# A change to a kernel

A Trainium2 kernel in Tile. Each change is traced through the code before it is run; then its result is given, and at the end why.

## The inputs

From the reference program:

~~~python
D_MODEL = 1024
BATCH = 1
SEQ = 256
DEPTH = 2
N_MIXERS = 4
EPS = 1e-6
F32 = jnp.float32
OUT_SCALE = 0.5
A_HEADS = 4
A_DQK = 128
A_DV = 256
A_CHUNK = 64
A_IN = 2 * A_HEADS * A_DQK + 2 * A_HEADS * A_DV + 2 * A_HEADS
B_HEADS = 8
B_DH = 128
B_BLOCK = 256
B_TOPK = 3
B_QBLOCK = 128
ROPE_THETA = 500000.0
ROPE_DIMS = B_DH // 4
B_IN = 3 * B_HEADS * B_DH
C_HEADS = 4
C_DK = D_MODEL // C_HEADS
C_DV = 2 * C_DK
C_CHUNK = 128
C_ROPE_THETA = 10000.0
C_IN = 2 * C_HEADS * C_DK + 2 * C_HEADS * C_DV
D_RNN = D_MODEL
D_BLOCKS = 4
D_BW = D_RNN // D_BLOCKS
D_CONV = 4
LRU_C = 8.0
D_FF = ((8 * D_MODEL // 3 + 255) // 256) * 256
N_LAYERS_A = len(range(0, DEPTH, N_MIXERS))
N_LAYERS_B = len(range(1, DEPTH, N_MIXERS))
N_LAYERS_C = len(range(2, DEPTH, N_MIXERS))
N_LAYERS_D = len(range(3, DEPTH, N_MIXERS))
kernel_name = 'interleaved_mlstm_moba_retention_rglru_trunk'
~~~

The reference program's inputs, by name, type and shape:

~~~text
x: float32 [1, 256, 1024]
positions: int32 [1, 256]
norm_mix: float32 [2, 1024]
norm_ffn: float32 [2, 1024]
ffn_w_in: float32 [2, 1024, 5632]
ffn_w_out: float32 [2, 2816, 1024]
a_w_in: float32 [1, 1024, 3080]
a_b_gates: float32 [1, 8]
a_g_out: float32 [1, 4, 256]
a_w_out: float32 [1, 1024, 1024]
b_w_in: float32 [1, 1024, 3072]
b_g_q: float32 [1, 128]
b_g_k: float32 [1, 128]
b_w_out: float32 [1, 1024, 1024]
c_w_in: float32 [0, 1024, 6144]
c_g_out: float32 [0, 4, 512]
c_w_out: float32 [0, 2048, 1024]
d_w_in: float32 [0, 1024, 2048]
d_conv_w: float32 [0, 4, 1024]
d_conv_b: float32 [0, 1024]
d_w_gates: float32 [0, 4, 256, 512]
d_b_gates: float32 [0, 4, 512]
d_lru: float32 [0, 1024]
d_w_out: float32 [0, 1024, 1024]
~~~

## The kernel

This version passes the check below. Parts that the changes do not touch are left out, as marked.

~~~python
import heapq
import math
from contextlib import ExitStack
import numpy as np
import concourse.bass as bass
import concourse.tile as tile
from concourse import mybir
from concourse._compat import with_exitstack
F32 = mybir.dt.float32
F16 = mybir.dt.float16
BF16 = mybir.dt.bfloat16
I32 = mybir.dt.int32
AF = mybir.ActivationFunctionType
ALU = mybir.AluOpType
AX = mybir.AxisListType
PSUM = bass.MemoryType.PSUM
P = 128
D = 1024
KD = D // P
S = 256
NT = S // P
EPS = 1e-6
BIG = -1.0e30
WS = 2048.0
AS = 16.0
HS = 1.0 / 4.0
PS = AS * WS
A_H, A_DK, A_DV = 4, 128, 256
A_SQ, A_SV = A_H * A_DK, A_H * A_DV
B_H, B_DH = 8, 128
ROPE_HALF = 16
ROPE_THETA = 500000.0
D_FF = 2816
NFF = D_FF // P
PSC = 1024.0
PA = 16.0
KS = 16.0
A_SCALE = PA * A_DK ** -0.5 / (AS * AS)
DL = {
    "norm": 0.24, "warm": 10, "warm2": 1, "cs": 5.1, "cm": 5.47,
    "mc": 43.69, "args": 13.6, "argn": 1.86, "head1": 2.09, "head0": 10, "headn": 1.87, "atta": 4.34, "zg": 7.18,
}
RAWBUFS, WBUFS = 5, 8
START = [
    ("square", 0), ("rms", 0), ("flip", 0, 0), ("flip", 0, 1), ("square", 1), ("gain",), ("rms", 1), ("uh", 0, 0),
    ("wl", 0), ("ul", 0, 0), ("v", 0, 0), ("flip", 1, 0), ("flip", 1, 1), ("wh", 3), ("wh", 1), ("wh", 2),
    ("wl", 1), ("uh", 1, 0), ("wl", 2), ("ul", 1, 0), ("v", 0, 1), ("v", 0, 2), ("wh", 6), ("v", 1, 0), ("wl", 3),
# ... lines 48 to 51 left out
class Pace:
    def __init__(self):
        self.now, self.jobs, self.n, self.busy, self.hook = 0.0, [], 0, False, None
        self.free = dict(ACT=0.0, DVE=0.0, POOL=0.0, DMA=0.0)
        self.input = self.end = 0.0
        self.chains, self.waiting = [], []
    def work(self, engine, us, lag=0.1):
        self.free[engine] = max(self.now, self.free[engine], self.input) + us
        self.end = self.free[engine] + lag
        if self.input:
            self.input = self.end
    def due(self, engine, us):
        return any(c.todo[0][0] == engine and c.ready < self.now + us for c in self.chains if c.todo)
    def when(self, test, fn):
        job = [0.0, 0, fn]
        self.waiting.append((test, job))
        return job
    def later(self, us, fn):
        job = [self.now + us, self.n, fn]
        self.n += 1
        heapq.heappush(self.jobs, job)
        return job
    def finish(self, job):
        if job[2] is not None:
            fn, job[2] = job[2], None
            busy, self.busy = self.busy, True
            fn()
            self.busy = busy
    def spend(self, us):
        self.now += us
        if self.busy:
            return
        if self.hook is not None:
            self.hook()
        for test, job in list(self.waiting):
            if job[2] is None or test():
                self.waiting.remove((test, job))
                self.finish(job)
        while self.jobs and self.jobs[0][0] <= self.now:
            self.finish(heapq.heappop(self.jobs))
class Chain:
    def __init__(self, pace, todo, lands=False):
        self.pace, self.todo, self.lands, self.ready = pace, list(todo), lands, pace.end
        pace.chains.append(self)
        self.arm()
    def arm(self):
        self.job = self.pace.later(self.ready - 0.3 - self.pace.now, self.step)
    def step(self):
        pace = self.pace
        fn = self.todo.pop(0)[1]
        pace.input = max(self.ready, pace.now)
        fn()
        self.ready, pace.input = pace.end, 0.0
        if self.todo:
            self.arm()
        else:
            pace.chains.remove(self)
    def finish(self):
        while self.todo:
            self.pace.finish(self.job)
    def through(self):
        return not self.todo and self.pace.now >= self.ready
class Engine:
    COST = dict(ACT=(0.14, 1270.0), DVE=(0.1, 960.0), POOL=(0.15, 440.0))
    def __init__(self, engine, name, pace):
        self.engine, self.name, self.pace = engine, name, pace
# ... lines 118 to 121 left out
        def run(*args, **kw):
            n = max(math.prod(x.shape[1:]) for x in list(args) + list(kw.values()) if hasattr(x, "shape"))
            a, b = self.COST[self.name]
            us = a + n / b + (0.1 if kw.get("accum_out") is not None else 0.0)
            if kw.get("op") == ALU.pow:
                us = 1.04
            self.pace.work(self.name, us)
            return fn(*args, **kw)
        return run
class Counted:
    def __init__(self, nc, pace):
        self.nc, self.vector, self.scalar, self.gpsimd = (
            nc, Engine(nc.vector, "DVE", pace), Engine(nc.scalar, "ACT", pace), Engine(nc.gpsimd, "POOL", pace))
    def __getattr__(self, name):
        return getattr(self.nc, name)
def in_queue_order(tc):
    last = {}
    for i in list(tc.nc.cur_bb.bb.instructions):
        if i.engine in last:
            tc.add_manual_dep(i, last[i.engine].name,
                              mybir.DependencyInfo(mybir.DependencyClass.NoSync, mybir.DependencyReason.DATA),
                              reason="queue order")
        last[i.engine] = i
@with_exitstack
def trunk(ctx: ExitStack, tc: tile.TileContext, a: dict, out: bass.AP):
    pace = Pace()
    nc = Counted(tc.nc, pace)
    const = ctx.enter_context(tc.tile_pool(name="const", bufs=1))
    wpool = ctx.enter_context(tc.tile_pool(name="wpool", bufs=1))
    act = ctx.enter_context(tc.tile_pool(name="act", bufs=2))
    small = ctx.enter_context(tc.tile_pool(name="small", bufs=4))
    px = ctx.enter_context(tc.tile_pool(name="px", bufs=4, space=PSUM))
    py = ctx.enter_context(tc.tile_pool(name="py", bufs=4, space=PSUM))
    def xbank(name):
        return px.tile([P, 512], F32, tag="x", name=name)
    def ybank(name):
        return py.tile([P, 512], F32, tag="y", name=name)
    def mm(dst, lhsT, rhs, start, stop):
        nc.tensor.matmul(dst, lhsT, rhs, start=start, stop=stop)
    wa, wb = a["a_w_in"][0], a["b_w_in"][0]
    VCOL, OCOL, GCOL = 2 * A_SQ, 2 * A_SQ + A_SV, 2 * A_SQ + 2 * A_SV
    SB = B_H * B_DH
    def k4(raw):
        return raw.rearrange("p (k n) -> p k n", k=4)
    def in_rows(w, col, half):
        rows = w[half * 512:(half + 1) * 512, col:col + 512].rearrange("(k p) n -> p k n", p=P)
        return lambda raw: [(k4(raw)[:, k, :], rows[:, k, :]) for k in range(4)]
    def ffn_rows(w, f, half):
        src = [w[half * 512:(half + 1) * 512, g * D_FF + f * 256:g * D_FF + (f + 1) * 256].rearrange("(k p) n -> p k n", p=P)
               for g in range(2)]
        return lambda raw: [(k4(raw)[:, 2 * k:2 * k + 2, g * 256:(g + 1) * 256], src[g][:, 2 * k:2 * k + 2, :])
                            for k in range(2) for g in range(2)]
    def out_rows(w, i):
        rows = w[i * 256:(i + 1) * 256, :].rearrange("(k p) n -> p k n", p=P)
        return lambda raw: [(raw[:, (2 * k + n) * 512:(2 * k + n + 1) * 512], rows[:, k, n * 512:(n + 1) * 512])
                            for k in range(2) for n in range(2)]
    specs = []
    for w, cols in ((wa, (VCOL, 0, A_SQ, VCOL + 512, OCOL, OCOL + 512)), (wb, [g * SB + i * 512 for i, g in
                    ((0, 0), (0, 1), (1, 0), (1, 1), (0, 2), (1, 2))])):
        l = 0 if w is wa else 1
        specs += [in_rows(w, c, half) for c in cols for half in range(2)]
        specs += [out_rows((a["a_w_out"], a["b_w_out"])[l][0], i) for i in range(KD // 2)]
        specs += [ffn_rows(a["ffn_w_in"][l], f, half) for f in range(NFF // 2) for half in range(2)]
        specs += [out_rows(a["ffn_w_out"][l], i) for i in range(NFF // 2)]
    class Weights:
        def __init__(self):
            self.raws, self.parts = [], []
            self.highs = self.lows = self.taken = self.freed = 0
            self.hold, self.owed, self.landed, self.split = False, 0, {}, {}
            self.quarters = []
        def load(self, whole=True):
            i = len(self.raws)
            raw = wpool.tile([P, 2048], F32, tag="raw", bufs=RAWBUFS, name=f"raw{i}")
            self.raws.append(raw)
            self.quarters += [(i, view, src) for view, src in specs[i](raw)]
            while whole and self.quarters:
                self.quarter()
        def quarter(self):
            i, view, src = self.quarters.pop(0)
            nc.sync.dma_start(view, src)
            pace.work("DMA", 0.73)
            self.landed[i] = pace.end + 2.2
        def half(self, n):
            return slice(n % 2 * 1024, (n % 2 + 1) * 1024)
        def high(self):
            i, sl = self.highs // 2, self.half(self.highs)
            if i == len(self.parts):
                self.parts.append([wpool.tile([P, 2048], F16, tag=f"w{x}", bufs=WBUFS, name=f"w{x}{i}") for x in "hl"])
            nc.scalar.activation(self.parts[i][0][:, sl], self.raws[i][:, sl], AF.Copy, scale=WS)
            self.split[self.highs] = pace.end
            self.highs += 1
        def low(self):
            i, sl = self.lows // 2, self.half(self.lows)
            h, l = self.parts[i]
            nc.vector.scalar_tensor_tensor(l[:, sl], self.raws[i][:, sl], WS, h[:, sl], op0=ALU.mult, op1=ALU.subtract)
            self.lows += 1
            self.owed += 1 - self.lows % 2
        def load_owed(self, whole=False):
            if self.owed and len(self.raws) < len(specs):
                self.load(whole)
                self.owed -= 1
        def loaded(self, i):
            return i < len(self.raws) and not any(q[0] <= i for q in self.quarters) and self.landed.get(i, 0.0) < pace.now + 0.3
        def ahead(self):
            for _ in range(2):
                if not self.quarters:
                    self.load_owed()
                if self.quarters and pace.free["DMA"] < pace.now + 0.5:
                    self.quarter()
            if self.hold:
                return
            lead = self.lows // 2 - self.taken
            near, room = (0.7, 0.35) if lead < 3 else (1.6, 0.2) if lead < 5 else (3.0, 0.0)
            if self.lows < self.highs and pace.free["DVE"] <= pace.now + room and self.split[self.lows] < pace.now + 0.3 \
                    and (lead < 2 or not pace.due("DVE", near)):
                self.low()
            if self.highs < 2 * (self.freed + WBUFS) and pace.free["ACT"] <= pace.now + room \
                    and self.loaded(self.highs // 2) and (lead < 2 or not pace.due("ACT", near)):
                self.high()
        def take(self, n):
            while self.lows < 2 * (self.taken + n):
                if len(self.raws) < self.lows // 2 + 2:
                    self.load_owed(True)
                while self.quarters and self.quarters[0][0] <= self.lows // 2:
                    self.quarter()
                if self.lows == self.highs:
                    self.high()
                self.low()
            res = self.parts[self.taken:self.taken + n]
            self.taken += n
            return res
        def take_k(self, n, k):
            ps = [(h.rearrange("p (k n) -> p k n", k=k), l.rearrange("p (k n) -> p k n", k=k)) for h, l in self.take(n)]
            return [(h[:, j, :], l[:, j, :]) for h, l in ps for j in range(k)]
        def free(self, n):
            self.freed += n
    ws = Weights()
    ident = const.tile([P, P], F32, name="ident")
# ... lines 260 to 262 left out
    rows_mix = const.tile([KD, P], F32, name="rows_mix")
    zero16 = act.tile([P, 1024], F16, tag="n16", bufs=2, name="zero16")[:, 0:512]
    nc.vector.memset(zero16, 0.0)
    zerob = const.tile([P, P], BF16, name="zerob")
    nc.gpsimd.memset(zerob, 0.0)
    mhalf = const.tile([P, 8], F32, name="mhalf")
    nc.vector.memset(mhalf, -0.5)
    hres = [const.tile([P, D], F32, name=f"x{t}") for t in range(NT)]
# ... lines 271 to 274 left out
    for half in range(2):
        raw = wpool.tile([P, 2048], F32, tag="raw", bufs=RAWBUFS, name=f"raw{half}")
# ... lines 277 to 282 left out
    for _ in range(RAWBUFS - 2):
        ws.load()
    warm = ybank("warm")
    for _ in range(DL['warm']):
        mm(warm, zero16[:, 0:P], zero16, True, True)
    def gain_cols(name, rows, n):
        b = ybank(name)
        nc.tensor.transpose(b[:, 0:n], rows[0:n, :], ident[0:n, 0:n])
        cols = const.tile([P, n], F32, name=f"cols_{name}")
        return b, cols
    def bcast_row(dst, src, n):
        nc.gpsimd.dma_start(dst, bass.AP(tensor=src.tensor, offset=src.offset, ap=[[0, P], [1, n]]))
    def new_u(name):
        both = act.tile([P, KD, 2, S], F16, tag="u16", bufs=1, name=f"u16_{name}")
        return both[:, :, 0, :], both[:, :, 1, :], both
    def square_half(t, n, ss):
        junk = act.tile([P, 512], F32, tag="junk", bufs=1, name="junk")
        nc.scalar.activation(junk, hres[t][:, n * 512:(n + 1) * 512], AF.Square, accum_out=ss[:, n:n + 1])
    def residual_half(t, n, bank, scale, ss=None):
        sl = slice(n * 512, (n + 1) * 512)
        nc.vector.scalar_tensor_tensor(hres[t][:, sl], bank, scale, hres[t][:, sl], op0=ALU.mult, op1=ALU.add)
        if ss is not None:
            square_half(t, n, ss)
    def new_ss(t):
        return small.tile([P, 2], F32, name="ss")
    def rms_factor(ss):
        s1 = small.tile([P, 1], F32, name="s1")
        nc.vector.tensor_scalar(s1, ss[:, 0:1], ss[:, 1:2], D * EPS, op0=ALU.add, op1=ALU.add)
        r = small.tile([P, 1], F32, name="r")
        nc.gpsimd.tensor_tensor(r, s1, mhalf[:, 0:1], op=ALU.pow)
        return r
    def rms(name, t, ss, engine):
        r = rms_factor(ss)
        un = act.tile([P, D], F32, tag="u", name=f"u_{name}")
        for j in range(2):
            sl = slice(j * 512, (j + 1) * 512)
            engine.tensor_scalar(un[:, sl], hres[t][:, sl], r, 1.0, op0=ALU.mult, op1=ALU.mult)
        return un
    def gain_row(src):
        grow = act.tile([P, D], F32, tag="grow", bufs=1, name="grow")
        bcast_row(grow, src, D)
        return grow
    def norm(name, t, ss, grow, u):
        r = rms_factor(ss)
        un = act.tile([P, D], F32, tag="u", name=f"u_{name}{t}")
        c = math.sqrt(D) * AS
        def rest():
            for j in range(2):
                sl = slice(j * 512, (j + 1) * 512)
                v = un[:, sl].rearrange("p (k n) -> p k n", k=4)
                n16 = new16()
                h, l = (n16.rearrange("p (k x s) -> p k x s", k=4, x=2)[:, :, x, :] for x in range(2))
                nc.scalar.activation(h, v, AF.Copy, scale=c)
                nc.vector.scalar_tensor_tensor(l, v, c, h, op0=ALU.mult, op1=ALU.subtract)
                flip16(u[2][:, 4 * j:4 * j + 4, :, t * P:(t + 1) * P].rearrange("p k x s -> p (k x) s"),
                       n16)
        for j in range(2):
            sl = slice(j * 512, (j + 1) * 512)
            nc.vector.scalar_tensor_tensor(un[:, sl], hres[t][:, sl], r, grow[:, sl], op0=ALU.mult, op1=ALU.mult)
        return pace.later(DL['norm'], rest)
    def transpose4(pt, src):
        for i in range(4):
            nc.tensor.transpose(pt[:, i * P:(i + 1) * P], src[:, i * P:(i + 1) * P], ident)
        pace.spend(0.44)
    def split_cols(dh, dl, pt, gcols, k0, t, part):
        sl = slice(t * P, (t + 1) * P)
        for i in range(4):
            src, g, h = pt[:, i * P:(i + 1) * P], gcols[:, k0 + i:k0 + i + 1], dh[:, k0 + i, sl]
            if part == "uh":
                nc.scalar.activation(h, src, AF.Copy, scale=g)
            else:
                nc.vector.scalar_tensor_tensor(dl[:, k0 + i, sl], src, g, h, op0=ALU.mult, op1=ALU.subtract)
    def flip16(dst, src):
        nc.sync.dma_start(dst, src, transpose=True)
        pace.work("DMA", 1.9, 1.3)
    def new16():
        return act.tile([P, 1024], F16, tag="n16", bufs=2, name="n16")
    def parts16(dst, src, engine):
        nc.scalar.activation(dst[:, 0, :], src, AF.Copy)
        engine.tensor_tensor(dst[:, 1, :], src, dst[:, 0, :], op=ALU.subtract)
    def two_parts(dst, src, scale):
        nc.scalar.activation(dst[0], src, AF.Copy, scale=scale)
        nc.vector.scalar_tensor_tensor(dst[1], src, scale, dst[0], op0=ALU.mult, op1=ALU.subtract)
    def proj_tok(dst, u, w, t, ks=range(KD)):
        uh, ul, _ = u
        sl = slice(t * P, (t + 1) * P)
        n = dst.shape[-1]
        for k in ks:
            wh, wl = w[k]
            mm(dst, uh[:, k, sl], wh, k == 0, False)
            mm(dst, uh[:, k, sl], wl, False, False)
            mm(dst, ul[:, k, sl], wh, False, k == KD - 1)
            pace.spend(3 * (n / 2400 + 0.0025))
    def acc_chunk(banks, yh, yl, w, t, first, last, ns=(0, 1)):
        wh, wl = w
        sl = slice(t * P, (t + 1) * P)
        for lhs, rhs, s0, s1 in ((yh, wh, first, False), (yh, wl, False, False), (yl, wh, False, last)):
            for n in ns:
                mm(banks[n], lhs[:, sl], rhs[:, n * 512:(n + 1) * 512], s0, s1)
        pace.spend(0.647 * len(ns))
    u = new_u("a")
    for half in range(2):
        h = wpool.tile([P, 2048], F16, tag="wh", bufs=WBUFS, name=f"wh{half}")
        l = wpool.tile([P, 2048], F16, tag="wl", bufs=WBUFS, name=f"wl{half}")
        ws.parts.append((h, l))
    ws.highs = ws.lows = 4
    w = ws.take_k(2, 4)
    bv0 = [xbank(f"av0{t}") for t in range(NT)]
    def split_chunk(k, op):
        raw = k4(ws.raws[k // 4])[:, k % 4, :]
        if op == "wh":
            nc.scalar.activation(w[k][0], raw, AF.Copy, scale=WS)
        else:
            nc.vector.scalar_tensor_tensor(w[k][1], raw, WS, w[k][0], op0=ALU.mult, op1=ALU.subtract)
    ss = [new_ss(t) for t in range(NT)]
# ... lines 398 to 401 left out
    for _ in range(DL['warm2']):
        mm(warm, zero16[:, 0:P], zero16, True, True)
    un, pts = {}, {}
# ... lines 405 to 429 left out
    pool_a = tc.tile_pool(name="pa", bufs=1)
    pa = pool_a.__enter__()
    gr = pa.tile([P, KD, 8], F32, name="gr")
    nc.gpsimd.dma_start(gr, wa[:, GCOL:].rearrange("(k p) n -> p k n", p=P))
    bgate = pa.tile([P, 8], F32, name="bgate")
    bcast_row(bgate, a["a_b_gates"][0], 8)
    triu = pa.tile([P, P], F32, name="triu")
    ones = pa.tile([P, P], F32, name="ones")
# ... lines 438 to 440 left out
    gout = pa.tile([P, A_SV], F32, name="gout")
    bcast_row(gout, a["a_g_out"][0], A_SV)
    neg_st = pa.tile([P, P], BF16, name="neg_st")
    nc.gpsimd.affine_select(out=neg_st, in_=zerob, pattern=[[1, P]], compare_op=ALU.is_ge, fill=BIG,
                            base=0, channel_multiplier=-1)
    neg_ts = const.tile([P, P], BF16, name="neg_ts")
    nc.gpsimd.affine_select(out=neg_ts, in_=zerob, pattern=[[-1, P]], compare_op=ALU.is_ge, fill=BIG,
                            base=0, channel_multiplier=1)
    identb = const.tile([P, P], BF16, name="identb")
    nc.gpsimd.tensor_copy(identb, ident)
    sel = pa.tile([96, A_H, P], BF16, name="sel")
    m3 = pa.tile([96, S], BF16, name="m3")
# ... lines 453 to 457 left out
    zrow = pa.tile([A_H, S], F32, name="zrow")
    nc.gpsimd.memset(zrow, 0.0)
    va = [pa.tile([P, NT, A_SV], F16, name=f"va{x}") for x in "hl"]
    ones16 = pa.tile([P, 1], F16, name="ones16")
    nc.gpsimd.memset(ones16, 1.0 / PA)
    posi = const.tile([P, NT], I32, name="posi")
    nc.gpsimd.dma_start(posi, a["positions"].rearrange("b (t p) -> p (b t)", p=P))
    gqk = const.tile([P, 2, B_DH], F32, name="gqk")
    bcast_row(gqk[:, 0, :], a["b_g_q"][0], B_DH)
    bcast_row(gqk[:, 1, :], a["b_g_k"][0], B_DH)
    def v_evac(i, t, b):
        two_parts([x[:, t, i * 512:(i + 1) * 512] for x in va], b, 1.0 / WS)
    for t in range(NT):
        v_evac(0, t, bv0[t])
    gh = pa.tile([P, KD, 8], F16, name="gh")
    gl = pa.tile([P, KD, 8], F16, name="gl")
    gate = pa.tile([P, NT, 8], F32, name="gate")
    def g4(name):
        return pa.tile([P, NT, A_H], F32, name=name)
# ... lines 477 to 494 left out
    def cumsum(lf):
        pf = ybank("pf")
        mm(pf[:, 0:A_H], triu, lf[:, 0, :], True, True)
        mm(pf[:, A_H:2 * A_H], ones, lf[:, 0, :], True, False)
        mm(pf[:, A_H:2 * A_H], triu, lf[:, 1, :], False, True)
        nc.vector.tensor_copy(fcum, pf[:, 0:2 * A_H].rearrange("p (t h) -> p t h", t=NT))
        nc.vector.tensor_tensor(acol, gi, fcum, op=ALU.subtract)
    mrow = []
    def cummax():
# ... lines 504 to 506 left out
        m, r1 = (pa.tile([A_H, S], F32, name=n) for n in ("mrow", "mrest"))
        part = pa.tile([A_H, S], BF16, name="part")
# ... lines 509 to 515 left out
    def maxcol():
        pm = ybank("pm")
        for t in range(NT):
            nc.tensor.transpose(pm[:, t * A_H:(t + 1) * A_H], mrow[0][:, t * P:(t + 1) * P], ident[0:A_H, 0:A_H])
        nc.vector.tensor_tensor(mcol, fcum, pm[:, 0:2 * A_H].rearrange("p (t h) -> p t h", t=NT), op=ALU.add)
        nc.scalar.activation(em, mcol, AF.Exp, scale=-1.0)
    wt = pa.tile([P, A_H, 384], F32, name="wt")
    def decay(h):
        b = ybank(f"arg{h}")
        mm(b[:, 0:256], sel[:, h, :], m3, True, False)
        mm(b[:, 0:128], identb, neg_st, False, True)
        mm(b[:, 256:384], sel[:, h, :], m3[:, P:], True, False)
        mm(b[:, 256:384], identb, neg_st, False, True)
        nc.scalar.activation(wt[:, h, 0:256], b[:, 0:256], AF.Exp, bias=acol[:, 0, h:h + 1])
        nc.scalar.activation(wt[:, h, 256:384], b[:, 256:384], AF.Exp, bias=acol[:, 1, h:h + 1])
        pace.spend(0.3)
    aT = [pa.tile([P, 2 * A_H, S], F16, name=f"{n}T") for n in "qk"]
    def qk_done(g, t, b):
        n16 = new16()
        two_parts([n16[:, x * 512:(x + 1) * 512] for x in range(2)], b, 1.0 / WS)
        flip16(aT[g][:, :, t * P:(t + 1) * P], n16)
# ... lines 537 to 552 left out
    zg = pa.tile([P, NT, A_SV], F32, name="zg")
    def scores(h):
        for job in (cs, cm, mc, args[h]):
# ... lines 556 to 562 left out
        pt = pa.tile([P, 384], F32, tag="pt", bufs=2, name="pt")
        nc.vector.scalar_tensor_tensor(pt, b[:, 0:384], A_SCALE, wt[:, h, :], op0=ALU.mult, op1=ALU.mult)
        p16 = pa.tile([P, 2, 384], F16, tag="p16", bufs=2, name="p16")
        parts16(p16, pt, nc.vector)
        return p16
    def attend_a(h, pt):
        nb = ybank(f"num{h}")
        den = xbank(f"den{h}")
        sl = slice(h * A_DV, (h + 1) * A_DV)
# ... lines 572 to 584 left out
        ssq = small.tile([P, NT], F32, name="ssq")
        for t in range(NT):
            junk = act.tile([P, 512], F32, tag="junk", bufs=1, name="junk")
            nc.scalar.activation(junk[:, :A_DV], nb[:, t * A_DV:(t + 1) * A_DV], AF.Square, accum_out=ssq[:, t:t + 1])
        dm = small.tile([P, NT], F32, name="dm")
        nc.vector.scalar_tensor_tensor(dm, den[:, 0:NT], -1.0, em[:, :, h], op0=ALU.mult, op1=ALU.max)
        nc.vector.tensor_tensor(dm, den[:, 0:NT], dm, op=ALU.max)
        rd = small.tile([P, NT], F32, name="rd")
        nc.vector.reciprocal(rd, dm)
        q1 = small.tile([P, NT], F32, name="q1")
# ... lines 595 to 598 left out
        cc = small.tile([P, NT], F32, name="cc")
        nc.gpsimd.tensor_tensor(cc, q1, rd, op=ALU.mult)
        def scale():
            for t in range(NT):
                sl = slice(h * A_DV, (h + 1) * A_DV)
                nc.vector.scalar_tensor_tensor(zg[:, t, sl], nb[:, t * A_DV:(t + 1) * A_DV], cc[:, t:t + 1], gout[:, sl],
                                               op0=ALU.mult, op1=ALU.mult)
        zjobs[h] = pace.later(DL['zg'], scale)
    ajobs, zjobs, sjobs = {}, {}, {}
    def head(h):
        pt = scores(h)
        ajobs[h] = pace.later(DL['atta'], lambda: attend_a(h, pt))
    for i in range(2):
        if i == 1:
            w = ws.take_k(2, 4)
            for t in range(NT):
                b = xbank(f"av1{t}")
# ... lines 616 to 618 left out
        for h in (2 * i, 2 * i + 1):
            sjobs[h] = pace.later(DL[f'head{i}'] + DL['headn'] * (h % 2), lambda h=h: head(h))
    yT = pa.tile([P, 2, KD, S], F16, name="yT")
    yjobs = {}
    def y_part(i, t, b):
        sg = pa.tile([P, 512], F32, tag="sg", bufs=2, name=f"sg{i}{t}")
        nc.scalar.activation(sg, b, AF.Sigmoid, scale=1.0 / PS)
        def gated():
            for h in (2 * i, 2 * i + 1):
                for jobs in (sjobs, ajobs, zjobs):
                    pace.finish(jobs[h])
            nc.vector.scalar_tensor_tensor(sg, sg, math.sqrt(A_DV) * AS, zg[:, t, i * 512:(i + 1) * 512],
                                           op0=ALU.mult, op1=ALU.mult)
        y16 = new16().rearrange("p (x n) -> p x n", x=2)
        def low():
            nc.vector.tensor_tensor(y16[:, 1, :], sg, y16[:, 0, :], op=ALU.subtract)
            flip16(yT[:, i, :, t * P:(t + 1) * P], y16.rearrange("p x n -> p (x n)"))
        yjobs[i, t] = Chain(pace, [("DVE", gated), ("ACT", lambda: nc.scalar.activation(y16[:, 0, :], sg, AF.Copy)), ("DVE", low)], True)
    for i in range(2):
        w = ws.take_k(2, 4)
        for t in range(NT):
            b = xbank(f"ao{i}{t}")
            proj_tok(b, u, w, t)
            y_part(i, t, b)
        ws.free(2)
    def out_proj(name, y, ready, u_next, grow):
        w = []
        banks = [[xbank(f"{name}o{t}{n}") for n in range(2)] for t in range(NT)]
        def part(t, ks, ns=(0, 1)):
            for k in ks:
                if len(w) <= k:
                    w.extend(ws.take_k(1, 2))
                ready(t, k)
                acc_chunk(banks[t], *y(k), w[k], t, k == 0, k == KD - 1, ns)
        half = KD // 2
        part(0, range(half))
        part(1, range(half), (0,))
        part(0, range(half, KD))
        ss = new_ss(0)
        for n in range(2):
            residual_half(0, n, banks[0][n], 1.0 / PS, ss)
        j0 = norm(name, 0, ss, grow, u_next)
        ss = new_ss(1)
        for n in range(2):
            part(1, range(half if n == 0 else 0, KD), (n,))
            ws.hold = True
            residual_half(1, n, banks[1][n], 1.0 / PS, ss)
        pace.finish(j0)
        ws.free(4)
        return norm(name, 1, ss, grow, u_next)
    def ready_a(t, k):
        yjobs[k // 4, t].finish()
    grow = gain_row(a["norm_ffn"][0])
    u = new_u("f0")
    j1 = out_proj("a", lambda k: (yT[:, k // 4, k % 4], yT[:, k // 4, 4 + k % 4]), ready_a, u, grow)
    pool_a.__exit__(None, None, None)
    def ffn(l, u, j1, u_next, grow, middle):
        pool_f = tc.tile_pool(name=f"pf{l}", bufs=1)
        pfp = pool_f.__enter__()
        hT = pfp.tile([P, NFF // 2, 4, S], F16, name=f"h{l}")
        def hid(k):
            return hT[:, k // 2, k % 2], hT[:, k // 2, 2 + k % 2]
        def hidden(f, t, w):
            b = (xbank, ybank)[t](f"gu{l}{f}{t}")
            proj_tok(b, u, w, t)
            sg = pfp.tile([P, 256], F32, tag="fsg", bufs=2, name=f"fsg{l}{f}{t}")
            nc.scalar.activation(sg, b[:, 0:256], AF.Silu, scale=1.0 / PS)
            hf = pfp.tile([P, 256], F32, tag="fh", bufs=4, name=f"fh{l}{f}{t}")
            h16 = new16()[:, 0:512]
            h2 = h16.rearrange("p (x n) -> p x n", x=2)
            def prod():
                nc.vector.scalar_tensor_tensor(hf, b[:, 256:512], HS / PS, sg, op0=ALU.mult, op1=ALU.mult)
            def low():
                nc.vector.tensor_tensor(h2[:, 1, :], hf, h2[:, 0, :], op=ALU.subtract)
                flip16(hT[:, f, :, t * P:(t + 1) * P], h16)
            hjobs[f, t] = Chain(pace, [("DVE", prod), ("ACT", lambda: nc.scalar.activation(h2[:, 0, :], hf, AF.Copy)), ("DVE", low)])
        hjobs = {}
        w = [ws.take_k(2, 4) for _ in range(2)]
        for t in range(NT):
            if t == 1:
                pace.finish(j1)
                ws.hold = False
            for f in range(2):
                hidden(f, t, w[f])
                if t == 1:
                    ws.free(2)
        for f in range(2, NFF // 2):
            w = ws.take_k(2, 4)
            for t in range(NT):
                hidden(f, t, w)
            ws.free(2)
            if f == 2 and middle is not None:
                middle()
        banks = [[xbank(f"f{l}o{t}{n}") for n in range(2)] for t in range(NT)]
        npc, tail = NFF // 2, 4
        for i in range(npc - tail):
            w = ws.take_k(1, 2)
            for j in range(2):
                k = 2 * i + j
                for t in range(NT):
                    hjobs[k // 2, t].finish()
                    acc_chunk(banks[t], *hid(k), w[j], t, k == 0, False)
            ws.free(1)
        w = ws.take_k(tail, 2)
        k0 = NFF - 2 * tail
        scale = 1.0 / (WS * HS)
        orow = out.rearrange("b s d -> (b s) d")
        job = None
        for t in range(NT):
            last_layer = u_next is None
            ss = None if last_layer else new_ss(t)
            for ns in ((0, 1),) if t == 0 else ((0,), (1,)):
                for j in range(2 * tail):
                    k = k0 + j
                    hjobs[k // 2, t].finish()
                    acc_chunk(banks[t], *hid(k), w[j], t, False, k == NFF - 1, ns)
                if t == 1:
                    ws.hold = True
                for n in ns:
                    residual_half(t, n, banks[t][n], scale, ss)
                    if last_layer:
                        sl = slice(n * 512, (n + 1) * 512)
                        nc.sync.dma_start(orow[t * P:(t + 1) * P, sl], hres[t][:, sl])
            if not last_layer:
                if job is not None:
                    pace.finish(job)
                job = norm(f"f{l}", t, ss, grow, u_next)
        ws.free(tail)
        pool_f.__exit__(None, None, None)
        return job
    ng = 2
    pos = const.tile([P, NT], F32, name="pos")
    inv = const.tile([P, ROPE_HALF], F32, name="inv")
    gq = const.tile([P, B_DH], F32, name="gq")
    tab = const.tile([P, ng, NT, 4, ROPE_HALF], F32, name="tab")
    def rope_tables():
# ... lines 755 to 759 left out
        ang = small.tile(shp, F32, name="ang")
# ... lines 761 to 766 left out
        for off, shift in ((0.0, 0.0), (0.25, math.pi / 2)):
            kk = small.tile(shp, F32, name=f"kk{len(res)}")
# ... lines 769 to 771 left out
            rr = small.tile(shp, F32, name=f"rr{len(res)}")
# ... lines 773 to 778 left out
            sn = small.tile(shp, F32, name=f"sn{len(res)}")
            nc.scalar.activation(sn, rr, AF.Sin)
            res.append(sn)
        sin, cos = res
        for g in range(ng):
# ... lines 784 to 791 left out
        nc.gpsimd.memset(gq[:, 0:2 * ROPE_HALF], sc)
        nc.gpsimd.tensor_tensor(gq[:, 2 * ROPE_HALF:], gqk[:, 0, 2 * ROPE_HALF:], gqk[:, 1, 2 * ROPE_HALF:], op=ALU.mult)
        nc.gpsimd.tensor_scalar(gq[:, 2 * ROPE_HALF:], gq[:, 2 * ROPE_HALF:], sc, 1.0, op0=ALU.mult, op1=ALU.mult)
    def middle():
        pace.later(1.0, rope_tables)
    u_next = new_u("b")
    j1 = ffn(0, u, j1, u_next, gain_row(a["norm_mix"][1]), middle)
    u = u_next
    pool_b = tc.tile_pool(name="pb", bufs=1)
    pb = pool_b.__enter__()
    qkT = [pb.tile([P, 2, 8, S], F16, name=f"b{n}T") for n in "qk"]
    vb = [pb.tile([P, NT, D], F16, name=f"vb{x}") for x in "hl"]
    tjobs = {}
    def qk_norm(g, i, t, b):
        sq = act.tile([P, 512], F32, tag="junk", bufs=1, name="sq")
        ss = small.tile([P, 4], F32, name="ss4")
        for h in range(4):
            sl = slice(h * B_DH, (h + 1) * B_DH)
            nc.scalar.activation(sq[:, sl], b[:, sl], AF.Square, accum_out=ss[:, h:h + 1])
        c = 1.0 if g == 0 else KS ** -2
        pace.input = pace.end
        nc.gpsimd.tensor_scalar(ss, ss, B_DH * EPS * PS * PS, c, op0=ALU.add, op1=ALU.mult)
        rs = small.tile([P, 4], F32, name="rs4")
        nc.gpsimd.tensor_tensor(rs, ss, mhalf[:, 0:4], op=ALU.pow)
        pace.input = 0.0
        qn = pb.tile([P, 4, B_DH], F32, tag="qn", bufs=3, name="qn")
        src = qn.rearrange("p h d -> p (h d)")
        n16 = new16().rearrange("p (x n) -> p x n", x=2)
        def scale():
            for h in range(4):
                bh = b[:, h * B_DH:(h + 1) * B_DH]
                if g == 0:
                    nc.vector.scalar_tensor_tensor(qn[:, h, :], bh, rs[:, h:h + 1], gq, op0=ALU.mult, op1=ALU.mult)
                else:
                    nc.scalar.activation(qn[:, h, :], bh, AF.Copy, scale=rs[:, h:h + 1])
        def rotate():
            H = ROPE_HALF
            t1 = pb.tile([P, 4, 2, 2 * H], F32, tag="t1", bufs=2, name="t1")
            shp = [P, 4, 2, 2 * H]
            nc.vector.tensor_tensor(t1, qn[:, :, 0:2 * H].unsqueeze(2).to_broadcast(shp),
                                    tab[:, g, t].rearrange("p (a b) n -> p a (b n)", a=2).unsqueeze(1).to_broadcast(shp),
                                    op=ALU.mult)
            for o in range(2):
                nc.vector.tensor_tensor(qn[:, :, o * H:(o + 1) * H], t1[:, :, 0, o * H:(o + 1) * H],
                                        t1[:, :, 1, (1 - o) * H:(2 - o) * H], op=ALU.add)
        def high():
            nc.scalar.activation(n16[:, 0, :], src, AF.Copy)
        def low():
            nc.vector.tensor_tensor(n16[:, 1, :], src, n16[:, 0, :], op=ALU.subtract)
            flip16(qkT[g][:, i, :, t * P:(t + 1) * P], n16.rearrange("p x n -> p (x n)"))
        tjobs[g, i, t] = Chain(pace, [("DVE" if g == 0 else "ACT", scale), ("DVE", rotate), ("ACT", high), ("DVE", low)], True)
    vjobs, last = {}, [0.0]
    def parts_chain(dst, src, scale):
        nc.scalar.activation(dst[0], src, AF.Copy, scale=scale)
        return Chain(pace, [("DVE", lambda: nc.vector.scalar_tensor_tensor(dst[1], src, scale, dst[0],
                                                                           op0=ALU.mult, op1=ALU.subtract))])
    def v_done(i, t, b):
        vjobs[i, t] = parts_chain([x[:, t, i * 512:(i + 1) * 512] for x in vb], b, 1.0 / WS)
    pts = {}
    def softmax(h):
        for t in range(NT):
            for g in range(2):
                tjobs[g, h // 4, t].finish()
        b = ybank(f"s{h}")
        (qh, ql), (kh, kl) = [(x[:, h // 4, h % 4], x[:, h // 4, 4 + h % 4]) for x in qkT]
        for t in range(NT):
            dst = b[:, t * P:t * P + (t + 1) * P]
            sl, ks = slice(t * P, (t + 1) * P), slice(0, (t + 1) * P)
            mm(dst, qh[:, sl], kh[:, ks], True, False)
            mm(dst, qh[:, sl], kl[:, ks], False, False)
            mm(dst, ql[:, sl], kh[:, ks], False, False)
            mm(b[:, 2 * t * P:(2 * t + 1) * P], identb, neg_ts, False, True)
        pace.spend(0.6)
        mx = small.tile([P, NT], F32, name="mx")
        p = pb.tile([P, 384], F32, tag="p", bufs=4, name="p")
        sm = small.tile([P, NT], F32, name="sm")
        rs = small.tile([P, NT], F32, name="rsm")
        p16 = pb.tile([P, 2, 384], F16, tag="p16", bufs=3, name="p16")
        cols = (slice(0, 128), slice(128, 384))
        def biggest():
            for t in range(NT):
                nc.vector.tensor_reduce(mx[:, t:t + 1], b[:, cols[t]], axis=AX.X, op=ALU.max, negate=True)
        def exps():
            for t in range(NT):
                nc.scalar.activation(p[:, cols[t]], b[:, cols[t]], AF.Exp, bias=mx[:, t:t + 1], accum_out=sm[:, t:t + 1])
        def factor():
            nc.vector.tensor_scalar(sm, sm, 1.0 / PSC, None, op0=ALU.mult)
            nc.vector.reciprocal(rs, sm)
        def high():
            for t in range(NT):
                nc.scalar.activation(p16[:, 0, cols[t]], p[:, cols[t]], AF.Copy, scale=rs[:, t:t + 1])
        def low():
            for t in range(NT):
                nc.vector.scalar_tensor_tensor(p16[:, 1, cols[t]], p[:, cols[t]], rs[:, t:t + 1], p16[:, 0, cols[t]],
                                               op0=ALU.mult, op1=ALU.subtract)
            pT = pb.tile([P, 2, 3, P], F16, tag="pT", bufs=6, name=f"pT{h}")
            flip16(pT.rearrange("p x c s -> p (x c) s"), p16.rearrange("p x n -> p (x n)"))
            pts[h] = [pT[:, x].rearrange("p c s -> p (c s)") for x in range(2)]
        last[0] = pace.now
        pace.end = pace.now + 0.15
        fjobs[h] = Chain(pace, [("DVE", biggest), ("ACT", exps), ("DVE", factor), ("ACT", high), ("DVE", low)], True)
    fjobs = {}
    oh = pb.tile([P, KD, S], F16, name="oh")
    ol = pb.tile([P, KD, S], F16, name="ol")
    def attend_b(hp):
        b = ybank(f"o{hp}")
        for j in range(2):
# ... lines 899 to 905 left out
            for st, mv, n in ((0, 0, 0), (0, 1, 1), (1, 0, 2)):
                mm(b[:, c + P:c + S], vb[st][:, 1, sl], pts[h][mv][:, 256:384], False, n == 2)
        pace.spend(1.0)
        parts[hp] = parts_chain([x[:, 2 * hp:2 * hp + 2, :] for x in (oh, ol)], b.rearrange("p (h s) -> p h s", h=2), 1.0 / PSC)
    sjobs, ojobs, parts = {}, {}, {}
    def scores_when(h):
        chains = [tjobs[g, h // 4, t] for g in range(2) for t in range(NT)]
        return lambda: all(c.through() for c in chains) and pace.now >= last[0] + 1.7
    def outputs_when(hp):
        def test():
            return all(2 * hp + j in fjobs and fjobs[2 * hp + j].through() for j in range(2)) \
                and all((hp // 2, t) in vjobs and vjobs[hp // 2, t].through() for t in range(NT))
        return test
    for i in range(2):
        ww = {}
        order = [(0, 0), (1, 0), (0, 1), (1, 1)] if i == 0 else [(0, 0), (0, 1), (1, 0), (1, 1)]
        for g, t in order:
            if g not in ww:
                ww[g] = ws.take_k(2, 4)
            if i == 0 and t == 1 and g == 0:
                pace.finish(j1)
                ws.hold = False
            b = xbank(f"b{g}{i}{t}")
            proj_tok(b, u, ww[g], t)
            qk_norm(g, i, t, b)
            if t == 1:
                ws.free(2)
        for h in range(4 * i, 4 * i + 4):
            sjobs[h] = pace.when(scores_when(h), lambda h=h: softmax(h))
    for i in range(2):
        w = ws.take_k(2, 4)
        for t in range(NT):
            b = xbank(f"bv{i}{t}")
# ... lines 939 to 941 left out
        for hp in (2 * i, 2 * i + 1):
            ojobs[hp] = pace.when(outputs_when(hp), lambda hp=hp: attend_b(hp))
    def ready_b(t, k):
        pace.finish(ojobs[k // 2])
        parts[k // 2].finish()
    grow = gain_row(a["norm_ffn"][1])
    u = new_u("f1")
    j1 = out_proj("b", lambda k: (oh[:, k, :], ol[:, k, :]), ready_b, u, grow)
# ... lines 950 to 952 left out
_INS = ["x", "positions", "norm_mix", "norm_ffn", "ffn_w_in", "ffn_w_out", "a_w_in", "a_b_gates", "a_g_out",
        "a_w_out", "b_w_in", "b_g_q", "b_g_k", "b_w_out"]
def kernel(**inputs):
# ... lines 956 to 959 left out
    for name in _INS:
        x = np.ascontiguousarray(inputs[name])
        arrays[f"in_{name}"] = x
        args[name] = nc.dram_tensor(f"in_{name}", x.shape, mybir.dt.from_np(x.dtype), kind="ExternalInput").ap()
    out = nc.dram_tensor("out_0", (1, S, D), F32, kind="ExternalOutput").ap()
# ... lines 965 to 969 left out
~~~

## The check

Each version is built for the chip and then run in the instruction-level simulator with its race detector on. The run must end, and the outputs must be finite and agree with the reference within bounds. A version can fail by a data race, a semaphore race, a deadlock, NaN or inf, wrong values, a read of memory that it has not written, or a refusal by the build. The simulator fills memory that was never written with NaN and refuses most reads of bytes that still belong to an earlier tile. Tile gives a tile its slot at its first write; tiles of one tag take their slots in the order in which the code first writes them, while other ready work may be reordered; a deadlock over slots is found when the kernel is built.

## Change 1, to the kernel above

~~~diff
--- before.py
+++ after.py
@@ -37,7 +37,7 @@
 KS = 16.0
 A_SCALE = PA * A_DK ** -0.5 / (AS * AS)
 DL = {
-    "norm": 0.24, "warm": 10, "warm2": 1, "cs": 5.1, "cm": 5.47,
+    "warm": 10, "warm2": 1, "cs": 5.1, "cm": 5.47,
     "mc": 43.69, "args": 13.6, "argn": 1.86, "head1": 2.09, "head0": 10, "headn": 1.87, "atta": 4.34, "zg": 7.18,
 }
 RAWBUFS, WBUFS = 5, 8
@@ -187,7 +187,7 @@
         def __init__(self):
             self.raws, self.parts = [], []
             self.highs = self.lows = self.taken = self.freed = 0
-            self.hold, self.owed, self.landed, self.split = False, 0, {}, {}
+            self.owed, self.landed, self.split = 0, {}, {}
             self.quarters = []
         def load(self, whole=True):
             i = len(self.raws)
@@ -228,10 +228,8 @@
                     self.load_owed()
                 if self.quarters and pace.free["DMA"] < pace.now + 0.5:
                     self.quarter()
-            if self.hold:
-                return
             lead = self.lows // 2 - self.taken
-            near, room = (0.7, 0.35) if lead < 3 else (1.6, 0.2) if lead < 5 else (3.0, 0.0)
+            near, room = (0.7, 0.35) if lead < 4 else (1.6, 0.2) if lead < 6 else (3.0, 0.0)
             if self.lows < self.highs and pace.free["DVE"] <= pace.now + room and self.split[self.lows] < pace.now + 0.3 \
                     and (lead < 2 or not pace.due("DVE", near)):
                 self.low()
@@ -309,7 +307,9 @@
         s1 = small.tile([P, 1], F32, name="s1")
         nc.vector.tensor_scalar(s1, ss[:, 0:1], ss[:, 1:2], D * EPS, op0=ALU.add, op1=ALU.add)
         r = small.tile([P, 1], F32, name="r")
+        pace.input = pace.end
         nc.gpsimd.tensor_tensor(r, s1, mhalf[:, 0:1], op=ALU.pow)
+        pace.input = 0.0
         return r
     def rms(name, t, ss, engine):
         r = rms_factor(ss)
@@ -323,23 +323,36 @@
         bcast_row(grow, src, D)
         return grow
     def norm(name, t, ss, grow, u):
-        r = rms_factor(ss)
         un = act.tile([P, D], F32, tag="u", name=f"u_{name}{t}")
         c = math.sqrt(D) * AS
-        def rest():
-            for j in range(2):
-                sl = slice(j * 512, (j + 1) * 512)
-                v = un[:, sl].rearrange("p (k n) -> p k n", k=4)
-                n16 = new16()
-                h, l = (n16.rearrange("p (k x s) -> p k x s", k=4, x=2)[:, :, x, :] for x in range(2))
+        r, halves = [], []
+        def factor():
+            r.append(rms_factor(ss))
+        def split():
+            halves.extend(half(j) for j in range(2))
+        def half(j):
+            sl = slice(j * 512, (j + 1) * 512)
+            v = un[:, sl].rearrange("p (k n) -> p k n", k=4)
+            n16 = []
+            def scale():
+                nc.vector.scalar_tensor_tensor(un[:, sl], hres[t][:, sl], r[0], grow[:, sl], op0=ALU.mult, op1=ALU.mult)
+            def parts():
+                return (n16[0].rearrange("p (k x s) -> p k x s", k=4, x=2)[:, :, x, :] for x in range(2))
+            def high():
+                n16.append(new16())
+                h, l = parts()
                 nc.scalar.activation(h, v, AF.Copy, scale=c)
+            def low():
+                h, l = parts()
                 nc.vector.scalar_tensor_tensor(l, v, c, h, op0=ALU.mult, op1=ALU.subtract)
-                flip16(u[2][:, 4 * j:4 * j + 4, :, t * P:(t + 1) * P].rearrange("p k x s -> p (k x) s"),
-                       n16)
-        for j in range(2):
-            sl = slice(j * 512, (j + 1) * 512)
-            nc.vector.scalar_tensor_tensor(un[:, sl], hres[t][:, sl], r, grow[:, sl], op0=ALU.mult, op1=ALU.mult)
-        return pace.later(DL['norm'], rest)
+                flip16(u[2][:, 4 * j:4 * j + 4, :, t * P:(t + 1) * P].rearrange("p k x s -> p (k x) s"), n16[0])
+            return Chain(pace, [("DVE", scale), ("ACT", high), ("DVE", low)], True)
+        first = Chain(pace, [("DVE", factor), ("POOL", split)], True)
+        def finish():
+            first.finish()
+            for c in halves:
+                c.finish()
+        return finish
     def transpose4(pt, src):
         for i in range(4):
             nc.tensor.transpose(pt[:, i * P:(i + 1) * P], src[:, i * P:(i + 1) * P], ident)
@@ -629,11 +642,14 @@
                     pace.finish(jobs[h])
             nc.vector.scalar_tensor_tensor(sg, sg, math.sqrt(A_DV) * AS, zg[:, t, i * 512:(i + 1) * 512],
                                            op0=ALU.mult, op1=ALU.mult)
-        y16 = new16().rearrange("p (x n) -> p x n", x=2)
+        y16 = []
+        def high():
+            y16.append(new16())
+            nc.scalar.activation(y16[0][:, 0:512], sg, AF.Copy)
         def low():
-            nc.vector.tensor_tensor(y16[:, 1, :], sg, y16[:, 0, :], op=ALU.subtract)
-            flip16(yT[:, i, :, t * P:(t + 1) * P], y16.rearrange("p x n -> p (x n)"))
-        yjobs[i, t] = Chain(pace, [("DVE", gated), ("ACT", lambda: nc.scalar.activation(y16[:, 0, :], sg, AF.Copy)), ("DVE", low)], True)
+            nc.vector.tensor_tensor(y16[0][:, 512:1024], sg, y16[0][:, 0:512], op=ALU.subtract)
+            flip16(yT[:, i, :, t * P:(t + 1) * P], y16[0])
+        yjobs[i, t] = Chain(pace, [("DVE", gated), ("ACT", high), ("DVE", low)], True)
     for i in range(2):
         w = ws.take_k(2, 4)
         for t in range(NT):
@@ -653,17 +669,16 @@
         half = KD // 2
         part(0, range(half))
         part(1, range(half), (0,))
-        part(0, range(half, KD))
         ss = new_ss(0)
         for n in range(2):
+            part(0, range(half, KD), (n,))
             residual_half(0, n, banks[0][n], 1.0 / PS, ss)
         j0 = norm(name, 0, ss, grow, u_next)
         ss = new_ss(1)
         for n in range(2):
             part(1, range(half if n == 0 else 0, KD), (n,))
-            ws.hold = True
             residual_half(1, n, banks[1][n], 1.0 / PS, ss)
-        pace.finish(j0)
+        j0()
         ws.free(4)
         return norm(name, 1, ss, grow, u_next)
     def ready_a(t, k):
@@ -684,21 +699,24 @@
             sg = pfp.tile([P, 256], F32, tag="fsg", bufs=2, name=f"fsg{l}{f}{t}")
             nc.scalar.activation(sg, b[:, 0:256], AF.Silu, scale=1.0 / PS)
             hf = pfp.tile([P, 256], F32, tag="fh", bufs=4, name=f"fh{l}{f}{t}")
-            h16 = new16()[:, 0:512]
-            h2 = h16.rearrange("p (x n) -> p x n", x=2)
+            h2 = []
             def prod():
                 nc.vector.scalar_tensor_tensor(hf, b[:, 256:512], HS / PS, sg, op0=ALU.mult, op1=ALU.mult)
+            def high():
+                h2.append(new16()[:, 0:512])
+                nc.scalar.activation(h2[0][:, 0:256], hf, AF.Copy)
             def low():
-                nc.vector.tensor_tensor(h2[:, 1, :], hf, h2[:, 0, :], op=ALU.subtract)
-                flip16(hT[:, f, :, t * P:(t + 1) * P], h16)
-            hjobs[f, t] = Chain(pace, [("DVE", prod), ("ACT", lambda: nc.scalar.activation(h2[:, 0, :], hf, AF.Copy)), ("DVE", low)])
+                nc.vector.tensor_tensor(h2[0][:, 256:512], hf, h2[0][:, 0:256], op=ALU.subtract)
+                flip16(hT[:, f, :, t * P:(t + 1) * P], h2[0])
+            hjobs[f, t] = Chain(pace, [("DVE", prod), ("ACT", high), ("DVE", low)])
         hjobs = {}
-        w = [ws.take_k(2, 4) for _ in range(2)]
+        w = []
         for t in range(NT):
             if t == 1:
-                pace.finish(j1)
-                ws.hold = False
+                j1()
             for f in range(2):
+                if t == 0:
+                    w.append(ws.take_k(2, 4))
                 hidden(f, t, w[f])
                 if t == 1:
                     ws.free(2)
@@ -719,7 +737,7 @@
                     hjobs[k // 2, t].finish()
                     acc_chunk(banks[t], *hid(k), w[j], t, k == 0, False)
             ws.free(1)
-        w = ws.take_k(tail, 2)
+        w = []
         k0 = NFF - 2 * tail
         scale = 1.0 / (WS * HS)
         orow = out.rearrange("b s d -> (b s) d")
@@ -730,10 +748,10 @@
             for ns in ((0, 1),) if t == 0 else ((0,), (1,)):
                 for j in range(2 * tail):
                     k = k0 + j
+                    if len(w) <= j:
+                        w += ws.take_k(1, 2)
                     hjobs[k // 2, t].finish()
                     acc_chunk(banks[t], *hid(k), w[j], t, False, k == NFF - 1, ns)
-                if t == 1:
-                    ws.hold = True
                 for n in ns:
                     residual_half(t, n, banks[t][n], scale, ss)
                     if last_layer:
@@ -741,7 +759,7 @@
                         nc.sync.dma_start(orow[t * P:(t + 1) * P, sl], hres[t][:, sl])
             if not last_layer:
                 if job is not None:
-                    pace.finish(job)
+                    job()
                 job = norm(f"f{l}", t, ss, grow, u_next)
         ws.free(tail)
         pool_f.__exit__(None, None, None)
@@ -816,7 +834,7 @@
         pace.input = 0.0
         qn = pb.tile([P, 4, B_DH], F32, tag="qn", bufs=3, name="qn")
         src = qn.rearrange("p h d -> p (h d)")
-        n16 = new16().rearrange("p (x n) -> p x n", x=2)
+        n16 = []
         def scale():
             for h in range(4):
                 bh = b[:, h * B_DH:(h + 1) * B_DH]
@@ -835,10 +853,11 @@
                 nc.vector.tensor_tensor(qn[:, :, o * H:(o + 1) * H], t1[:, :, 0, o * H:(o + 1) * H],
                                         t1[:, :, 1, (1 - o) * H:(2 - o) * H], op=ALU.add)
         def high():
-            nc.scalar.activation(n16[:, 0, :], src, AF.Copy)
+            n16.append(new16())
+            nc.scalar.activation(n16[0][:, 0:512], src, AF.Copy)
         def low():
-            nc.vector.tensor_tensor(n16[:, 1, :], src, n16[:, 0, :], op=ALU.subtract)
-            flip16(qkT[g][:, i, :, t * P:(t + 1) * P], n16.rearrange("p x n -> p (x n)"))
+            nc.vector.tensor_tensor(n16[0][:, 512:1024], src, n16[0][:, 0:512], op=ALU.subtract)
+            flip16(qkT[g][:, i, :, t * P:(t + 1) * P], n16[0])
         tjobs[g, i, t] = Chain(pace, [("DVE" if g == 0 else "ACT", scale), ("DVE", rotate), ("ACT", high), ("DVE", low)], True)
     vjobs, last = {}, [0.0]
     def parts_chain(dst, src, scale):
@@ -923,8 +942,7 @@
             if g not in ww:
                 ww[g] = ws.take_k(2, 4)
             if i == 0 and t == 1 and g == 0:
-                pace.finish(j1)
-                ws.hold = False
+                j1()
             b = xbank(f"b{g}{i}{t}")
             proj_tok(b, u, ww[g], t)
             qk_norm(g, i, t, b)
~~~

### Trace

1. Hunks in order.
   - `DL`: the key `"norm"` goes.
   - `Weights.__init__`: `self.hold` goes.
   - `ahead`: the hold return goes, and the lead limits become 4 and 6.
   - `rms_factor`: `pace.input` is set around the POOL pow.
   - `norm`: the factor, scale, high and low all become `Chain` steps, and a `finish` closure is returned. Tags touched are `u` (2 slots), `n16` (2), `grow` (1), `s1`/`r` (4) and the u16 tile.
   - `y_part`, `hidden`, `qk_norm`: `new16()` moves into the `high` step.
   - `out_proj`: token tile 0's second half runs one bank at a time; `j0()` replaces `pace.finish(j0)`.
   - `ffn`: `take_k` is made lazily, `j1()` and `job()` are called, hold goes.
   - Block b: `j1()` is called, hold goes.

2. Names. Is any removed name still read? `DL['norm']` was read only in the old `norm`. The `ws.hold` lines in `out_proj`, `ffn` and block b are all deleted. The left-out lines are short and cannot be checked for it. `half` in `norm` is a local function, while `half = KD // 2` belongs to `out_proj`, a different scope. `split` calls `half(j)` only when the chain runs, after `half` is defined. `r[0]` is filled by `factor`, the first step of `first`; `split` comes second and creates the half chains. These names resolve.

3. `n16` moves. The tile takes its slot at its first write, and `high` makes that first write in both versions. The views match: `[:, 0:512]` and `[:, 512:1024]` equal x=0 and x=1 of "p (x n)" with x=2. In `hidden`, 0:256 and 256:512 of a 512-wide slice are the old halves. In `norm`, `parts()` returns a generator of two views that unpacks into `h, l`. The 3-D form is the old one. The written bytes are unchanged.

4. Could three `high` steps precede the first `low` with 2 slots? The third ACT write would then wait for the first tile's `low` and its transpose. A `low` issued soon after needs only its own `high`, so by itself this stalls without a cycle. A cycle would need a DVE instruction placed before that `low` that depends on an ACT instruction behind the third `high`; the forced `high()`/`low()` pairs in `take` could supply one. Whether the timing model ever lines these up cannot be formed from the printed lines. It stays a possible risk.

5. `out_proj` banks. For t=0, `part(0, range(half), …)` opens both banks with start at k=0. Then n=0 runs k=4..7 with stop at 7, `residual_half` reads bank 0, and n=1 does the same for bank 1. The banks are separate `xbank` tiles and each group is complete before its read. `ss[:, 0:1]` and `ss[:, 1:2]` are both written before `norm`. For t=1, n=0 ran k=0..3 earlier and now runs 4..7; n=1 runs 0..7. Every sum is complete.

6. `ffn` `take_k`. In the tail at t=0, j runs 0..7; `take_k(1, 2)` adds two chunks when `len(w) <= j`, so at j=0, 2, 4 and 6. That is four takes, as `ws.free(tail)` expects. For the first two f, `w` gets one entry of 8 chunks at each f when t=0. The counts agree.

7. `norm` is now deferred: who orders its reads of `grow`? Formerly the call itself issued `rms_factor` (DVE add, POOL pow) and both DVE scales reading `grow[:, sl]`, and only the conversions were put off. Now the call makes `first = Chain(pace, [("DVE", factor), ("POOL", split)], True)`. The constructor only runs `arm`, which pushes a job through `pace.later`. Nothing is issued until some `pace.spend` pops that job or `finish` is called.

8. Follow `j1 = out_proj("a", …)`. Its last statement is `return norm(name, 1, ss, grow, u_next)`. After that come `pool_a.__exit__`, the definition of `ffn`, constant tiles, `rope_tables` and `middle` definitions, and `u_next = new_u("b")`, then `j1 = ffn(0, u, j1, u_next, gain_row(a["norm_mix"][1]), middle)`. The `gain_row` argument is evaluated before `ffn`'s body begins. No `spend` stands among these lines, so neither `factor` nor either scale for t=1 has been issued.

9. What does `gain_row` issue there? `act.tile([P, D], F32, tag="grow", bufs=1, …)` and `bcast_row`, which is `nc.gpsimd.dma_start`. The tag has one slot, held by the tile loaded from `norm_ffn[0]`. That tile is still to be read by t=1's scales, since the closure keeps the old `grow`. Its release depends on all its accessors, so the new DMA must wait for those two scales.

10. What do the scales need? `scale` reads `r[0]`, produced in `rms_factor` by `nc.gpsimd.tensor_tensor(r, s1, mhalf[:, 0:1], op=ALU.pow)`. That POOL instruction is issued later, during `ffn`'s first `spend` calls, or at `j1()` when t=1 at the latest. In code order on the POOL queue the `grow` DMA is therefore first and the pow is behind it.

11. Could the builder simply put the pow ahead of the DMA? `in_queue_order` goes over all instructions and ties each one to the previous one with the same `i.engine`, reason "queue order". Its call is in the left-out lines, but the function is printed and has no other purpose. Under it the pow may not pass the DMA. The cycle is: DMA to the new `grow` → waits for the slot → needs t=1 scales → need `r` → pow → behind the DMA on POOL. Nothing outside can break it, because the slot count is 1.

12. Do other `gain_row` calls share this? The one before `out_proj("b", …)` follows block b, where `j1()` has finished the ffn norm, so its old tile has no reader left. The one before `out_proj("a", …)` is the first such call in the printed lines; the start steps before it are partly out. In ffn 0 the norm for t=0 is finished by `job()`, and both norms read the tile already loaded. Only the call in step 8 has the fault.

13. Could it show as stale data instead? That would need the slot to be handed over before the old tile's last reads. Releases depend on all accessors, so the wait is kept and the result is a stuck slot, not a read of foreign bytes.

14. Weighing. The `grow` cycle depends on code order alone, not on any timing, and is met at build, before any simulated value. The `n16` interleaving of step 4 is only possible and would end the same way. The forecast is a deadlock over the single `grow` slot; the remaining doubt is the unseen call of `in_queue_order`.

Verdict before the run: it deadlocks (chance of passing: 6 in 100).

### Result

The version deadlocked.

~~~text
DeadlockException: Deadlock detected!
Tile grow_1293 (needed by I-1294, InstDMACopy from kernel.py::292) is waiting for a slot of tag 'grow' (without tag= or offset=, a tile's tag is its name) of pool 'act' (bufs=1); all of that tag's slots are held by grow_1114.
If the tiles on a line above must be live at the same time, raise bufs= for their tag or give some of them another tag.
  line 983, in kernel: with tile.TileContext(nc) as tc:
~~~

## Trying a fix

Steps 8 to 11 found this fault: I-1294 is the early `gain_row(a["norm_mix"][1])` load into `grow_1293`, and `grow_1114` is the `norm_ffn[0]` tile holding the single slot. The load must follow `j1()`; moving it there needs no extra space, unlike a second slot.

~~~diff
--- before.py
+++ after.py
@@ -715,4 +715,6 @@
             if t == 1:
                 j1()
+                if u_next is not None:
+                    grow = gain_row(grow)
             for f in range(2):
                 if t == 0:
@@ -814,5 +816,5 @@
         pace.later(1.0, rope_tables)
     u_next = new_u("b")
-    j1 = ffn(0, u, j1, u_next, gain_row(a["norm_mix"][1]), middle)
+    j1 = ffn(0, u, j1, u_next, a["norm_mix"][1], middle)
     u = u_next
     pool_b = tc.tile_pool(name="pb", bufs=1)
~~~

After `j1()` the pow and both scales that read the old row are issued, so the new load waits only on earlier instructions. It still precedes the tail norms. The layer 1 call is left out; the `u_next` guard likely skips it. The main remaining risk is a hidden deadlock over the two `n16` slots, from conversions of several chains interleaving with forced weight splits as in step 4; nothing in this message points to one. Chance of passing: 77 in 100.

The patched version passed the check.

The run confirms that moving the `gain_row` load behind `j1()` closes the deadlock, and that the two-slot `n16` risk in the forecast did not arise in this check; the patched version was not run on a chip. The patch cures the fault. It keeps all of change 1 and gives up only the early place of the load in code. That the `u_next` guard skips the layer 1 load remains a guess at a left-out call. The try's sentence that the load must follow `j1()` is too strong: the load must only stand behind the pow and whatever else the two scales need on Pool, and a second `grow` slot would also break this cycle.

## Why change 1 failed

Tile releases a slot only after all accessors of the tile in it are done. With one slot, the new tile's write must therefore not stand ahead, on a queue kept in order, of anything that the old tile's readers need. Before the change, `norm` issued the factor and both scales at the call, so every reader and its pow stood before the Pool DMA. That `in_queue_order` holds Pool to code order rests on a left-out call.

On a chip. The build stops while the instructions are being ordered, so no program exists and nothing reaches a chip.

The trace in hindsight. The forecast was right; steps 7 to 11 decided it, by the real cause. Step 11 leaned on the left-out call of `in_queue_order`; the results fit that reading without showing the edge itself.

Step 4's doubt about two `n16` slots was not settled by the failure; the patched version keeps those `n16` lines and passes. Step 2 could not see the left-out lines for `ws.hold`; the patched version passed with the attribute gone from `Weights.__init__`.

To carry over. When a change defers a helper's reads into later jobs, check each tile it reads for a new tile of the same tag that needs its slot and is written in code before those jobs are issued. It deadlocks when something the deferred reads need is kept behind that write, as on a queue they share.
